# Down projection: engine split of the q = 6 evacuation, and the schedule of the last transposes and output stores

A Trainium2 kernel in Tile, reviewed for correctness before it was run.

## The reference

~~~python
import jax, jax.numpy as jnp
from jax import lax
import numpy as np
D_MODEL = 2048
BATCH = 1
SEQ = 512
DEPTH = 1
HEAD_DIM = 64
A_HEADS = 8
A_WIDTH = A_HEADS * HEAD_DIM
DILATED_PAIRS = ((128, 1), (512, 4), (2048, 16))
B_WIDTH = 512
CONV_WIDTH = 31
C_Q_HEADS = 16
C_KV_HEADS = 2
C_WIDTH = C_Q_HEADS * HEAD_DIM
C_WINDOW = 128
MIX_WIDTH = A_WIDTH + B_WIDTH + C_WIDTH
IN_WIDTHS = (A_WIDTH, A_WIDTH, A_WIDTH,
             B_WIDTH, B_WIDTH,
             C_WIDTH, C_KV_HEADS * HEAD_DIM, C_KV_HEADS * HEAD_DIM)
IN_WIDTH = sum(IN_WIDTHS)
D_FF = -(-(8 * D_MODEL) // (3 * 256)) * 256
BLOCK = 128
EPS = 1e-6
kernel_name = "hybrid_dilated_conformer_swa_sink_block"
def _rms_norm(x, g):
    xf = x.astype(jnp.float32)
    y = xf * lax.rsqrt(jnp.mean(xf * xf, axis=-1, keepdims=True) + EPS)
    return (y * g.astype(jnp.float32)).astype(x.dtype)
def _layer_norm(x, g, b):
    xf = x.astype(jnp.float32)
    mu = jnp.mean(xf, axis=-1, keepdims=True)
    var = jnp.mean(jnp.square(xf - mu), axis=-1, keepdims=True)
    y = (xf - mu) * lax.rsqrt(var + EPS)
    return (y * g.astype(jnp.float32) + b.astype(jnp.float32)).astype(x.dtype)
def _band_attention(q, k, v, max_dist, sinks=None):
    N, L, Hq, hd = q.shape
    Hk = k.shape[2]
    G = Hq // Hk
    blk = min(BLOCK, L)
    nb = -(-L // blk)
    Lp = nb * blk
    C = blk + max_dist
    qb = jnp.pad(q, ((0, 0), (0, Lp - L), (0, 0), (0, 0))).reshape(N, nb, blk, Hk, G, hd)
    kp = jnp.pad(k, ((0, 0), (max_dist, Lp - L), (0, 0), (0, 0)))
    vp = jnp.pad(v, ((0, 0), (max_dist, Lp - L), (0, 0), (0, 0)))
    idx = jnp.arange(nb)[:, None] * blk + jnp.arange(C)[None, :]
    kb = kp[:, idx]
    vb = vp[:, idx]
    s = jnp.einsum('nbqhgd,nbkhd->nbhgqk', qb, kb,
                   preferred_element_type=jnp.float32) * (hd ** -0.5)
    qpos = jnp.arange(nb)[:, None] * blk + jnp.arange(blk)[None, :]
    kpos = idx - max_dist
    dist = qpos[:, :, None] - kpos[:, None, :]
    valid = (dist >= 0) & (dist <= max_dist) & (kpos[:, None, :] >= 0)
    s = jnp.where(valid[None, :, None, None], s, -jnp.inf)
    m = jnp.max(s, axis=-1)
    if sinks is not None:
        sk = sinks.astype(jnp.float32).reshape(Hk, G)[None, None, :, :, None]
        m = jnp.maximum(m, sk)
    p = jnp.exp(s - m[..., None])
    denom = jnp.sum(p, axis=-1)
    if sinks is not None:
        denom = denom + jnp.exp(sk - m)
    o = jnp.einsum('nbhgqk,nbkhd->nbqhgd', p, vb.astype(jnp.float32))
    denom_t = jnp.transpose(denom, (0, 1, 4, 2, 3))
    o = o / denom_t[..., None]
    lse = jnp.transpose(m, (0, 1, 4, 2, 3)) + jnp.log(denom_t)
    o = o.reshape(N, Lp, Hq, hd)[:, :L]
    lse = lse.reshape(N, Lp, Hq)[:, :L]
    return o, lse
def _dilated_mixture(q, k, v):
    B, S, H, hd = q.shape
    outs, lses = [], []
    for (w, d) in DILATED_PAIRS:
        def to_res(t):
            return t.reshape(B, S // d, d, H, hd).transpose(0, 2, 1, 3, 4).reshape(B * d, S // d, H, hd)
        o, lse = _band_attention(to_res(q), to_res(k), to_res(v), w // d)
        outs.append(o.reshape(B, d, S // d, H, hd).transpose(0, 2, 1, 3, 4).reshape(B, S, H, hd))
        lses.append(lse.reshape(B, d, S // d, H).transpose(0, 2, 1, 3).reshape(B, S, H))
    wts = jax.nn.softmax(jnp.stack(lses, axis=0), axis=0)
    return jnp.einsum('cbsh,cbshd->bshd', wts, jnp.stack(outs, axis=0))
def _conformer_conv(u, gate, conv_w, conv_b, ln_g, ln_b):
    h = u * jax.nn.sigmoid(gate)
    C = h.shape[-1]
    y = lax.conv_general_dilated(h, conv_w[:, None, :].astype(h.dtype), window_strides=(1,),
                                 padding=[(CONV_WIDTH - 1, 0)],
                                 dimension_numbers=('NWC', 'WIO', 'NWC'),
                                 feature_group_count=C)
    y = y + conv_b
    return jax.nn.silu(_layer_norm(y, ln_g, ln_b))
def setup_inputs(seed: int = 0) -> dict:
    key = jax.random.key(seed)
    ks = jax.random.split(key, 17)
    f32 = jnp.float32
    nrm = lambda k, shp: jax.random.normal(k, shp, dtype=f32)
    return {
        "x": nrm(ks[0], (BATCH, SEQ, D_MODEL)),
        "norm1_g": 1.0 + 0.02 * nrm(ks[1], (DEPTH, D_MODEL)),
        "w_in": nrm(ks[2], (DEPTH, D_MODEL, IN_WIDTH)) * D_MODEL ** -0.5,
        "a_q_g": 1.0 + 0.02 * nrm(ks[3], (DEPTH, HEAD_DIM)),
        "a_k_g": 1.0 + 0.02 * nrm(ks[4], (DEPTH, HEAD_DIM)),
        "conv_w": nrm(ks[5], (DEPTH, CONV_WIDTH, B_WIDTH)) * CONV_WIDTH ** -0.5,
        "conv_b": 0.02 * nrm(ks[6], (DEPTH, B_WIDTH)),
        "conv_ln_g": 1.0 + 0.02 * nrm(ks[7], (DEPTH, B_WIDTH)),
        "conv_ln_b": 0.02 * nrm(ks[8], (DEPTH, B_WIDTH)),
        "c_q_g": 1.0 + 0.02 * nrm(ks[9], (DEPTH, HEAD_DIM)),
        "c_k_g": 1.0 + 0.02 * nrm(ks[10], (DEPTH, HEAD_DIM)),
        "c_sinks": 0.5 * nrm(ks[11], (DEPTH, C_Q_HEADS)),
        "w_out": nrm(ks[12], (DEPTH, MIX_WIDTH, D_MODEL)) * MIX_WIDTH ** -0.5,
        "norm2_g": 1.0 + 0.02 * nrm(ks[13], (DEPTH, D_MODEL)),
        "w_gate": nrm(ks[14], (DEPTH, D_MODEL, D_FF)) * D_MODEL ** -0.5,
        "w_up": nrm(ks[15], (DEPTH, D_MODEL, D_FF)) * D_MODEL ** -0.5,
        "w_down": nrm(ks[16], (DEPTH, D_FF, D_MODEL)) * D_FF ** -0.5,
    }
def reference(x, norm1_g, w_in, a_q_g, a_k_g, conv_w, conv_b, conv_ln_g, conv_ln_b,
              c_q_g, c_k_g, c_sinks, w_out, norm2_g, w_gate, w_up, w_down):
    B, S, _ = x.shape
    splits = [int(s) for s in np.cumsum(IN_WIDTHS)[:-1]]
    for l in range(DEPTH):
        h = _rms_norm(x, norm1_g[l])
        proj = h @ w_in[l]
        aq, ak, av, bu, bg, cq, ck, cv = jnp.split(proj, splits, axis=-1)
        aq = _rms_norm(aq.reshape(B, S, A_HEADS, HEAD_DIM), a_q_g[l])
        ak = _rms_norm(ak.reshape(B, S, A_HEADS, HEAD_DIM), a_k_g[l])
        av = av.reshape(B, S, A_HEADS, HEAD_DIM)
        out_a = _dilated_mixture(aq, ak, av).reshape(B, S, A_WIDTH)
        out_b = _conformer_conv(bu, bg, conv_w[l], conv_b[l], conv_ln_g[l], conv_ln_b[l])
        cq = _rms_norm(cq.reshape(B, S, C_Q_HEADS, HEAD_DIM), c_q_g[l])
        ck = _rms_norm(ck.reshape(B, S, C_KV_HEADS, HEAD_DIM), c_k_g[l])
        cv = cv.reshape(B, S, C_KV_HEADS, HEAD_DIM)
        out_c, _ = _band_attention(cq, ck, cv, C_WINDOW - 1, sinks=c_sinks[l])
        out_c = out_c.reshape(B, S, C_WIDTH)
        mix = jnp.concatenate([out_a.astype(x.dtype), out_b.astype(x.dtype),
                               out_c.astype(x.dtype)], axis=-1)
        x = x + mix @ w_out[l]
        h2 = _rms_norm(x, norm2_g[l])
        x = x + (jax.nn.silu(h2 @ w_gate[l]) * (h2 @ w_up[l])) @ w_down[l]
    return x
_drawn_inputs = setup_inputs
def setup_inputs(seed=0):
    import zlib
    import numpy as np
    out = dict(_drawn_inputs(seed))
    spreads = {}
    factors = {'norm1_g': 6.191,
     'a_q_g': 8.0,
     'a_k_g': 8.0,
     'conv_b': 17.287,
     'conv_ln_g': 35.366,
     'conv_ln_b': 36.42,
     'c_q_g': 8.0,
     'c_k_g': 8.0,
     'c_sinks': 200.0,
     'norm2_g': 12.438}
    for name, (base, spread) in spreads.items():
        noise = np.random.default_rng([zlib.crc32(name.encode()), seed]).standard_normal(out[name].shape)
        drawn = base * np.exp(spread * noise) if base else spread * noise
        out[name] = __import__('jax').numpy.asarray(drawn.astype(out[name].dtype))
    for name, factor in factors.items():
        out[name] = (out[name] * factor).astype(out[name].dtype)
    return out
~~~

## The kernel before

This version passed the check below.

Parts that the change does not touch are left out, as marked.

~~~python
from collections import defaultdict
from contextlib import ExitStack
import concourse.bass as bass
import concourse.tile as tile
from concourse import mybir
from concourse._compat import with_exitstack
from concourse.masks import make_identity
F32 = mybir.dt.float32
F32R = mybir.dt.float32r
BF16 = mybir.dt.bfloat16
I32 = mybir.dt.int32
AF = mybir.ActivationFunctionType
ALU = mybir.AluOpType
P = 128
T = 512
NT = T // P
D = 2048
KT = D // P
HD = 64
HALF = (slice(0, HD), slice(HD, 2 * HD))
EPS = 1e-6
BIG = -1.0e30
NF = 44
F_CHUNKS = [44]
N_IN = 30
HEAD4 = 4
TAPS = 31
NB = 4
OUT_ORDER = (list(range(16)), [n + o for n in range(6) for o in (0, 8)] + [6, 7, 14, 15])
TAP_TICKS = 1.9
TAP_PAUSE = (197, 211)
SD, VD, EV = 7, 4, 1
C_TICKS = (1, 6, 2, 2, 2, 3, 5, 1, 4)
A_TICKS = (0, 8, 2, 1, 3, 1, 3, 1, 2)
PROJ = ("bu0 bg0 bu1 bg1 cv ck cq0 bu2 cq3 cq1 cq5 bu3 cq2 bg2 cq7 "
        "bg3 ak2 cq4 ak0 av0 cq6 aq0 ak1 av1 aq1 av2 aq2 ak3 av3 aq3").split()
ROWS = "c0 c1 c2 c4 c5 c3 c7 c6 a0 a1 b2 b1 b0 b3 a2 a3".split()
N_SLOTS = 73
RAW_PLAIN = "22b sb 21a 22a 11 sa 12".split()
RAW_BUFS = 8
RAW_EARLY = 5
SPLIT_BUFS = 3
X_AHEAD = 8
SPLIT_AHEAD = 2
WARM = 8
ORDER = (7, 1, 4, 6, 5, 2, 3)
TH = T // 2
NJ = KT // 2
NP = NF // 2
FEED = 46
NBLOCKS = NP // 2
RANGES = ((0, 4), (4, 7), (7, 11), (11, 14), (14, 18), (18, 22))
DOWN = [((r + g) % 2, r) for r in range(len(RANGES)) for g in range(2)]
LAID = (1, 7, 5, 6, 2, 3, 4)
# ... lines 55 to 75 left out
def kernel_body(ctx: ExitStack, tc: tile.TileContext, xT, wi, wo, wgu, wd, cst_in, outT):
    nc = tc.nc
    cp = ctx.enter_context(tc.tile_pool(name="consts", bufs=1))
    wp = ctx.enter_context(tc.tile_pool(name="weights", bufs=1))
    sp = ctx.enter_context(tc.tile_pool(name="slots", bufs=N_SLOTS))
    ctx.enter_context(tc.manual_schedule())
    psum = {"tiles": ctx.enter_context(tc.tile_pool(name="tiles", bufs=2, space=bass.MemoryType.PSUM))}
    stack = []
    def open_banks(**pools):
# ... lines 85 to 87 left out
        for name, bufs in pools.items():
            psum[name] = stack[-1].enter_context(
                tc.tile_pool(name=f"{name}{len(pools)}", bufs=bufs, space=bass.MemoryType.PSUM))
    open_banks(banks=6)
    ticks = Ticks()
    def slot(name, dt=F32, cols=T):
        return sp.tile([P, cols], dt, name=name, tag="s")
    def bank(name, cols=T, pool="banks"):
        return psum[pool].tile([P, cols], F32, name=name, tag="b")
# ... lines 97 to 101 left out
    def take(buf, key, n=1024):
        assert buf not in held
        held[buf] = key
        raws[key] = (wp.tile([P, 1024], F32, name=f"w{key}", tag=f"raw{buf}", bufs=1), n)
# ... lines 106 to 113 left out
    def plus(to, a, b, n, buf=None):
        def go():
            out = take(buf, to, n) if buf else raws[to][0]
            nc.gpsimd.tensor_add(out[:, :n], raws[a][0][:, :n], raws[b][0][:, :n])
        return go
    def up_block(pair, m, half, j):
# ... lines 120 to 123 left out
    for n in range(2 * NBLOCKS):
        base = len(works)
        keys = {c: {k: (k, f"u{n}{c}") for k in ("11", "12", "21", "22", "s")} for c in "AB"}
        for k in ("21", "11", "22", "12"):
            for i, c in enumerate("AB"):
                entries.append((bufs[c]["s" if k == "12" else k], keys[c][k],
                                up_block(n // 2 * 2, 2 - int(k[0]), int(k[1]) - 1, n % 2 * 4 + 2 * i)))
        for i, c in enumerate("AB"):
            key = keys[c]
# ... lines 133 to 139 left out
        bufs = {c: {"21": b["22"], "11": b["21"], "s": b["s"], "22": b["11"]} for c, b in bufs.items()}
    def down_block(g, i, half, first, end):
        return bass.AP(tensor=wd.tensor, offset=wd.offset + ((8 * i + 4 * g) * P * NF + half * NP + first) * P,
                       ap=[[NF * P, P], [P * P * NF, 4], [1, (end - first) * P]])
    for t, (g, r) in enumerate(DOWN):
        first, end = RANGES[r]
        base = len(works)
        keys, size = {}, {}
        for c, (lo, hi) in {"A": (first, first + 2), "B": (first + 2, end)}.items():
            keys[c] = {k: (k, f"d{t}{c}") for k in ("11", "12", "21", "22", "s")}
            size[c] = 4 * P * (hi - lo)
            bufs[c]["12"] = bufs[c]["s"]
        for k in ("21A", "11A", "21B", "11B", "22A", "22B", "12A", "12B"):
            c = k[2]
            span = (first, first + 2) if c == "A" else (first + 2, end)
            entries.append((bufs[c][k[:2]], keys[c][k[:2]], [down_block(g, int(k[0]) - 1, int(k[1]) - 1, *span)]))
        def add(c, out, one, other, buf=None):
            return plus(keys[c][out], keys[c][one], keys[c][other], size[c], buf)
# ... lines 158 to 168 left out
    def pump(limit, most=99):
        while at["entry"] < len(entries) and len(raws) < limit and entries[at["entry"]][0] not in held and most:
            most -= 1
            buf, key, parts = entries[at["entry"]]
            size = [part.shape[-1] * (part.shape[1] if len(part.shape) == 3 else 1) for part in parts]
            t, o = take(buf, key, sum(size)), 0
            for part, n in zip(parts, size):
                to = t[:, o:o + n]
# ... lines 177 to 186 left out
    def split_up_to(i):
        while at["split"] <= min(i, len(works) - 1):
# ... lines 189 to 191 left out
            hi = wp.tile([P, 1024], F32R, name=f"wh{u}", tag="hi", bufs=SPLIT_BUFS)
            lo = wp.tile([P, 1024], F32R, name=f"wl{u}", tag="lo", bufs=SPLIT_BUFS)
            if eng == "moves":
                near = psum["high"].tile([P, 1024], F32R, name=f"wn{u}", tag="h")
                src = t[:, :n].rearrange("p (n f c) -> p f n c", n=4, c=P)
                by = lambda x: x[:, :n].rearrange("p (f n c) -> p f n c", n=4, c=P)
                nc.scalar.copy(by(near), src)
                nc.scalar.copy(by(hi), src)
                nc.vector.tensor_sub(by(lo), src, by(near).bitcast(F32))
            elif eng or "high" not in psum:
                eng = eng or nc.vector
                (nc.vector.tensor_copy if u == 0 else nc.scalar.copy)(hi[:, :n], t[:, :n])
                lows.append((eng.tensor_sub, lo[:, :n], t[:, :n], hi[:, :n].bitcast(F32)))
                if not late_lows:
                    lows_now()
            else:
                near = psum["high"].tile([P, 1024], F32R, name=f"wn{u}", tag="h")
                nc.scalar.copy(near[:, :n], t[:, :n])
                nc.scalar.copy(hi[:, :n], t[:, :n])
                lows.append((nc.vector.tensor_sub, lo[:, :n], t[:, :n], near[:, :n].bitcast(F32)))
                if not late_lows:
# ... lines 213 to 235 left out
    cst = cp.tile([P, C_ALL], F32, name="cst")
# ... lines 237 to 252 left out
    nhalf = cp.tile([P, 8], F32, name="nhalf")
    nc.vector.memset(nhalf, -0.5)
    early = cp.tile([P, 1], F32, name="early")
    nc.scalar.activation(early, nhalf[:, :1], AF.Square)
    ident = cp.tile([P, P], F32, name="ident")
    make_identity(nc, ident)
    ones = cp.tile([P, 1], F32, name="ones")
# ... lines 260 to 270 left out
    def small(name, cols=NT):
        return cp.tile([P, cols], F32, name=name, tag="small", bufs=8)
# ... lines 273 to 276 left out
    gqk = cp.tile([P, 2], F32, name="gqk")
    nsink = cp.tile([P, 16], F32, name="nsink")
    di = slot("di", I32)
    nc.gpsimd.iota(di, pattern=[[-1, T]], base=3 * P, channel_multiplier=1)
    di2 = slot("di2", I32)
    nc.gpsimd.iota(di2[:, :P], pattern=[[-1, P]], base=0, channel_multiplier=1)
    def masks():
        df, m4, r = slot("df"), slot("m4", I32), slot("r")
# ... lines 285 to 314 left out
    def token_scale(acc, n, name, b=None):
# ... lines 316 to 323 left out
        nc.vector.tensor_scalar(v, b, 1.0 / n, EPS, op0=ALU.mult, op1=ALU.add)
        nc.gpsimd.tensor_tensor(r, v, nhalf[:, :NT], op=ALU.pow)
        return v, r
    g4 = [bank(f"in{j}") for j in range(HEAD4)]
# ... lines 328 to 367 left out
    c64 = cp.tile([P, NT], F32, name="c64")
# ... lines 369 to 385 left out
    def spread_r1():
        b = spread(r1, "r1s")
        nc.scalar.copy(r1b, b)
    hconv, yconv = {}, {}
    def glu_u(j, b):
        hconv[j] = slot(f"bu{j}")
        nc.vector.tensor_mul(hconv[j], b, r1b)
    def glu(j, bg):
        t = slot(f"bg{j}")
        nc.vector.tensor_mul(t, bg, r1b)
        nc.scalar.activation(t, t, AF.Sigmoid)
        nc.gpsimd.tensor_mul(hconv[j], hconv[j], t)
    def tap(j, i):
        w = TAPS - 1 - i
# ... lines 400 to 415 left out
    def ln_split():
        s = ln.pop("s")
        one, hi, lo = slot("one", F32R, P), slot("lnh", F32R), slot("lnl", F32R)
        nc.vector.tensor_scalar(one, ident, 0.0, 1.0, op0=ALU.mult, op1=ALU.add)
        nc.scalar.copy(hi, s)
        nc.vector.tensor_sub(lo, s, hi.bitcast(F32))
        ln["s"] = one, hi, lo
# ... lines 423 to 442 left out
    def head_scales(b, name, then):
        raw = slot(name + "raw")
        nc.scalar.copy(raw, b)
        def square():
            sq = slot(name + "sq")
            nc.scalar.activation(sq, raw, AF.Square)
            ticks.after(1, total, sq)
        def total(sq):
            part = cp.tile([P, NT, NT], F32, name=name + "p", tag="hsp", bufs=3)
# ... lines 452 to 460 left out
        def back(d):
            t = cp.tile([P, 2, 2, NT], F32, name=name + "t", tag="hst", bufs=3)
            nc.sync.dma_start(t.rearrange("p h a b -> p (h a b)"), d)
            ticks.after(2, power, t)
        def power(t):
            r = cp.tile([P, NT, 2], F32, name=name + "r", tag="hsr", bufs=4)
            by_head = r.rearrange("p b h -> p h b")
            nc.gpsimd.tensor_add(by_head, t[:, :, 0], t[:, :, 1])
            nc.gpsimd.tensor_add(r, r, c64[:, :, None].to_broadcast([P, NT, 2]))
            nc.gpsimd.tensor_tensor(r, r, nhalf.rearrange("p (a b) -> p a b", b=2), op=ALU.pow)
            then(r)
        ticks.after(1, square)
        return raw
    def do_q(box, b, name):
# ... lines 475 to 482 left out
        def high():
            nc.scalar.copy(q[0], raw)
            nc.scalar.copy(q[1][one], raw[two])
            ticks.after(1, low)
        def low():
# ... lines 488 to 493 left out
    def do_k(box, b, name, gi):
# ... lines 495 to 498 left out
        def widen(r):
            wide = slot(name + "wide")
            nc.scalar.copy(wide.rearrange("p (a b c) -> p a b c", a=NT, b=2),
                           r[:, :, :, None].to_broadcast([P, NT, 2, HD]))
            ticks.after(1, flip, wide)
# ... lines 504 to 512 left out
        def high(k):
            hi = slot(f"{name}hi", F32R)
            nc.scalar.copy(hi, k)
            ticks.after(1, low, k, hi)
        def low(k, hi):
# ... lines 518 to 526 left out
    def do_v(box, b, name):
# ... lines 528 to 534 left out
        def high(src):
            box["v"] = [slot(f"{name}{h}", F32R).rearrange("p (a b c) -> p a b c", a=NT, b=2) for h in range(2)]
            for h in range(2):
                nc.scalar.copy(box["v"][h][:, :, h], src[:, :, h])
            ticks.after(1, low, src)
        def low(src):
# ... lines 541 to 544 left out
    UNITS = {
# ... lines 546 to 548 left out
    TBANKS = {
# ... lines 550 to 553 left out
    def attention(kind, box, mix, mi, heads):
# ... lines 555 to 560 left out
        def head(h):
            es = {}
            d = cp.tile([P, 4, NT], F32, name=f"{name}d{h}", tag="soft", bufs=6)
# ... lines 564 to 606 left out
            def packed_high(b):
                hi = slot(f"{name}hp{h}", F32R)
                nc.scalar.copy(hi, b)
                ticks.after(EV, packed_low, b, hi)
            def packed_low(b, hi):
# ... lines 612 to 615 left out
            def spread_out(src, parts, what):
                by = src.rearrange("p (i c) -> p i c", c=P)
                for t in range(2):
                    parts[t] = slot(f"{name}{what}{h}{t}", F32R)
                    to = parts[t].rearrange("p (i c) -> p i c", c=P)
                    nc.gpsimd.affine_select(to[:, :3:2], by[:, 2 * t:2 * t + 2], pattern=[[0, 2], [1, P]],
                                            compare_op=ALU.is_ge, fill=0.0, base=0, channel_multiplier=-1)
                    n = 2 - t
                    nc.gpsimd.affine_select(to[:, 1:2 * n:2], by[:, 2 * t + 1:2 * t + 1 + n], pattern=[[0, n], [-1, P]],
                                            compare_op=ALU.is_gt, fill=0.0, base=0, channel_multiplier=1)
            def top(u):
# ... lines 627 to 663 left out
            def high(t, b, o):
                ph[t] = slot(f"{name}ph{h}{t}", F32R)
                nc.scalar.copy(ph[t][:, :o], b[:, :o])
                ticks.after(EV, low, t, b, o)
            def low(t, b, o):
# ... lines 669 to 686 left out
            def out_high(b):
                if h == 0:
                    st["mix"] = slot(f"mix_{mi}")
                nc.scalar.copy(st["mix"][HALF[h]], b[HALF[1 - h]])
                ticks.after(EV, out_rows, b)
            def out_rows(b):
# ... lines 693 to 724 left out
    def split_mix(name):
        if name not in m_hi:
            m = mix.pop(name)
            hi, lo = slot(f"mh_{name}", F32R), slot(f"ml_{name}", F32R)
            nc.scalar.copy(hi, m)
            nc.vector.tensor_sub(lo, m, hi.bitcast(F32))
            m_hi[name], m_lo[name] = hi, lo
# ... lines 732 to 738 left out
    for n, (j, i) in enumerate(taps):
        t_ln = 3 + int(n * TAP_TICKS)
        if t_ln >= TAP_PAUSE[0]:
            t_ln += TAP_PAUSE[1] - TAP_PAUSE[0]
# ... lines 743 to 754 left out
    for name in PROJ[HEAD4:]:
# ... lines 756 to 760 left out
        if kind == "b":
            ticks.after(0, glu_u if what == "u" else glu, int(j), b)
            continue
        if kind == "c":
# ... lines 765 to 773 left out
        if what == "q":
            if kind == "a":
                boxes.pop(j)
            attention(kind, box, mix, kind + j, (int(j), int(j) + 8) if kind == "c" else None)
    b = box = boxes = shared = None
    x2 = {}
# ... lines 780 to 830 left out
    def high(j, srcs):
        for q, src in srcs:
            ops[q, j] = slot(f"h{q}_{j}", F32R)
            nc.scalar.copy(ops[q, j][:, :TH], src)
        ticks.after(1, low, j, srcs)
    def low(j, srcs):
# ... lines 837 to 874 left out
    def norm2():
        b = psum["high"].tile([P, 1024], F32, name="r2s", tag="h")[:, :NT]
        n2["r"] = token_scale(ssum2, D, "n2", b)[1]
    acts = {}
    od = {p: tc.dram_tile([P, 7 * T], F32, name=f"od{p}") for p in range(NP)}
    evacs, extras = [], []
    def by_turns(x):
        return x.rearrange("p (b a j) -> p b a j", a=2, j=32)
    def by_tiles(x):
        return x.rearrange("p (a b j) -> p b a j", a=2, j=32)
    flip = [1]
    def run(queue):
        for fn, *args in queue.pop(0) if queue else ():
            fn(*args)
    def later(n, fn, *args, queue=evacs):
        while len(queue) <= n:
            queue.append([])
        queue[n].append((fn, *args))
    def piece(p, at, src):
        for k in range(src.shape[-1] // TH):
            q, part = LAID[at + k], by_turns(src[:, k * TH:(k + 1) * TH])
            t = slot(f"a{q}_{p}", F32R)
            nc.scalar.copy(by_tiles(t[:, :TH]), part)
            later(1, rest, p, at + k, t, part)
    def rest(p, at, t, part):
        nc.gpsimd.tensor_sub(by_tiles(t[:, TH:]), part, by_tiles(t[:, :TH].bitcast(F32)))
        later(1, nc.sync.dma_start, od[p][:, at * T:(at + 1) * T], t.bitcast(F32), queue=extras)
    class Pair:
        def __init__(self, dram, p, n):
            self.dram, self.p, self.n = dram, p, n
            for at, fn in ((0, self.read_l), (2, self.read_r), (9, self.sums), (10, self.piece_r), (12, self.piece_l),
                           (13, self.sum4), (14, self.piece_a), (16, self.piece_4)):
                later(at, fn, queue=extras)
        def read(self, n, name):
            t = slot(f"p{self.p}{name}")
# ... lines 910 to 918 left out
        def sums(self):
            self.a = slot(f"p{self.p}a")
            (c11, c12), (c21, c22), (n1, n2) = halves(self.l), halves(self.r), halves(self.a)
            nc.gpsimd.tensor_sub(n1, c11, c12)
            nc.gpsimd.tensor_sub(c12, c12, c22)
            nc.gpsimd.tensor_sub(n2, c12, c11)
        def sum4(self):
            nc.gpsimd.tensor_add(self.r[:, :TH], self.a[:, TH:], self.r[:, :TH])
        def piece_l(self):
            piece(self.p, 0, self.l)
# ... lines 929 to 937 left out
    class Up:
        def __init__(self, n):
            self.n = n
        def product(self, q):
            banks = outs[:2]
            outs[:] = outs[2:] + banks
            for c in range(2):
                sums_now()
                run(evacs)
                wh, wl = next_unit()
                for a, b in enumerate(banks):
# ... lines 949 to 955 left out
                yield
                run(extras)
            later(0, self.done, self.first == 0, q, banks)
        def keep(self, i, k, a, b):
            t = self.c[i, k, a] = slot(f"b{self.n}c{i}{k}{a}")
# ... lines 961 to 966 left out
        def add(self, i, k, a, b):
# ... lines 968 to 970 left out
            else:
                nc.vector.scalar_tensor_tensor(t, b, self.scale(k, a), t, op0=ALU.mult, op1=ALU.add)
        def less(self, k, a, b):
            t = self.c[1, k, a]
            nc.vector.tensor_sub(t, t, b)
        def done(self, first, q, banks):
# ... lines 977 to 979 left out
            for a, b in enumerate(banks):
# ... lines 981 to 984 left out
                elif q == 4:
                    by(1, 0, a, b)
                elif q == 6:
                    by(0, 1, a, b)
                    self.less(0, a, b)
                    self.less(1, a, b)
                elif q == 5:
                    self.less(1, a, b)
                else:
                    self.add(0, q - 2, a, b)
            if first:
                return
            if q in (6, 5):
                later(1, self.gate, 6 - q, queue=extras)
            elif q == 2:
                self.dram = tc.dram_tile([T, T], F32, name=f"bd{self.n}")
            if q in (2, 3):
                later(0, self.weigh, q - 2)
                later(2, self.turn, q - 2)
                later(3, self.store, q - 2, queue=extras)
            if q == 3:
                first, every = (34, 20) if self.n == NBLOCKS - 1 else (5, 13)
                for at in range(2):
                    later(first + every * at, Pair, self.dram, 2 * self.n + at, at, queue=extras)
        def scale(self, k, a):
            i = 2 * k + a
            return n2["r"][:, i:i + 1]
        def gate(self, k):
            for a in range(2):
                t = self.c[1, k, a]
                nc.scalar.activation(t, t, AF.Silu, scale=self.scale(k, a))
        def weigh(self, k):
            for a in range(2):
                t = self.c[0, k, a]
                if not self.n:
                    nc.vector.tensor_scalar(t, t, self.scale(k, a), None, op0=ALU.mult)
                nc.gpsimd.tensor_mul(t, t, self.c[1, k, a])
        def turn(self, k):
            for a in range(2):
                nc.vector.transpose(self.c[1, k, a], self.c.pop((0, k, a)))
        def store(self, k):
            for a in range(2):
                i = 2 * k + a
                nc.sync.dma_start(self.dram[i * P:(i + 1) * P], self.c.pop((1, k, a)))
    y = {}
    SUMS = [(g, i, k, a) for g in range(2) for i in (1, 0) for k in range(2) for a in range(2)]
    x2t = {key: tc.dram_tile([P, T], F32, name="x2t" + "".join(map(str, key))) for key in SUMS}
    def turned(dram, key, part):
        g, i, k, a = key
        c, t = 1024 * i + 512 * g, 256 * k + 64 * part + 32 * a
        return dram[c:c + T, t:t + 32].rearrange("(b i) t -> i b t", i=32)
    def by_blocks(t, part):
        return t[32 * part:32 * part + 32].rearrange("p (b j) -> p b j", j=32)
    turns = {}
    def turn_x2(key):
        z = turns[key] = slot("z")
        for part in range(4):
            nc.sync.dma_start(by_blocks(z, part), turned(x2d, key, part))
    def turn_x2_now(key):
        t = slot("zt")
        nc.vector.transpose(t, turns.pop(key))
        later(1, nc.sync.dma_start, x2t[key], t, queue=extras)
    feed = []
    for key in ORDER:
        feed += [(key, j) for j in range(*RANGES[0][:2])]
        feed += [n for n in SUMS if n[0] == DOWN[0][0] and n[1] == (key == 7)] if key in (1, 7) else []
    feed += [n for n in SUMS if n[0] != DOWN[0][0]]
    feed += [(q, j) for r in RANGES[1:] for q in ORDER for j in range(*r)]
    def load_next(n, limit=99):
        while feed and n and len(acts) < limit:
            key = feed.pop(0)
            n -= 1
            if len(key) == 4:
                y[key] = slot("y")
                nc.sync.dma_start(y[key], x2t[key])
            else:
                q, j = key
                acts[key] = slot(f"a{q}_{j}", F32R)
                at = LAID.index(q)
                nc.sync.dma_start(acts[key].bitcast(F32), od[j][:, at * T:(at + 1) * T])
    for n in range(NBLOCKS):
        blk = Up(n)
        for blk.first in (0, 4):
            for i, q in enumerate(ORDER):
                for c, _ in enumerate(blk.product(q)):
                    at_unit = (7 if blk.first else 0) * 2 + 2 * i + c
                    if ticks.due and at_unit % 2:
                        ticks.tick()
                    if n == 0 and at_unit == 12:
                        norm2()
                    if 1 <= n <= 8 and at_unit in (9, 23):
                        key = SUMS[2 * n - 2 + at_unit // 16]
                        turn_x2(key)
                        later(6, turn_x2_now, key)
                    if n == NBLOCKS - 1 and at_unit > 3:
                        load_next(1 + at_unit % 2)
                if n == NBLOCKS - 1:
                    for j in range(4):
                        ops.pop((q, blk.first + j))
    pairs_out = {}
    BACK = {(1, 0, 0): ("22", "A"), (1, 1, 1): ("22", "B"), (1, 1, 0): ("21", "A"), (1, 0, 1): ("21", "B"),
            (0, 1, 0): ("s", "A"), (0, 1, 1): ("s", "B"), (0, 0, 0): ("22", "A"), (0, 0, 1): ("22", "B")}
    def turn_back(key, lo=0, hi=T):
        g, i, k, a = key
        if (g, i, k) not in pairs_out:
            name, c = BACK[g, i, k]
            pairs_out[g, i, k] = wp.tile([P, 1024], F32, name=f"z{g}{i}{k}", tag=f"raw{final_bufs[c][name]}", bufs=1)
        z = pairs_out[g, i, k].rearrange("p (b a j) -> p a b j", a=2, j=32)[:, a, lo // 32:hi // 32]
        nc.vector.transpose(z, y[key][:, lo:hi].rearrange("p (b j) -> p b j", j=32))
        if hi == T:
            y.pop(key)
    def put(g, i, k, lo=0, hi=T, engs=(nc.sync,)):
        out, z = outT.rearrange("n p t -> (n p) t"), pairs_out[g, i, k]
        c = 1024 * i + 512 * g
        for part in range(4):
            to = out[c + lo:c + hi, 256 * k + 64 * part:256 * k + 64 * part + 64]
            engs[part % len(engs)].dma_start(to.rearrange("(b i) t -> i b t", i=32),
                                             z[32 * part:32 * part + 32, 2 * lo:2 * hi].rearrange("p (b j) -> p b j", j=64))
    class Down:
        def __init__(self, t):
            self.t, (self.g, r) = t, DOWN[t]
            self.pairs = range(*RANGES[r])
            self.drops = t % 2 == 1
            self.final = r == len(RANGES) - 1
            self.end = t == len(DOWN) - 1
        def product(self, k, q):
            banks = outs[:2]
            outs[:] = outs[2:] + banks
            fresh = q in (7, 1, 5, 2)
            tail = self.end and k == 6
            units = []
            for c in range(2):
                sums_now()
                run(evacs)
                units.append((next_unit(), list(enumerate(self.pairs[2 * c:2 * c + 2]))))
                if not tail:
                    for a in range(2):
                        self.multiply(q, banks[a], units[c:], a, 0, T, c == 0 and fresh, c == 1)
                    load_next(1, FEED)
                    run(extras)
            if tail:
                out = banks + outs[:1]
                sides = psum["high"].tile([P, 2, T], F32, name="sides", tag="h")
                last = [slot(f"end{c}")[:, :TH].rearrange("p (b a j) -> p b a j", a=2, j=32) for c in range(2)]
                def turn(a):
                    src = y[self.sum(0, 1, a)]
                    for c in range(2):
                        nc.tensor.transpose(sides[:, c, a * P:(a + 1) * P], src[:, TH + c * P:TH + (c + 1) * P], ident)
                    for c in range(2):
                        eng, copy = ((nc.vector, nc.vector.tensor_copy), (nc.scalar, nc.scalar.copy))[c if a else 1]
                        copy(last[c][:, :, a], sides[:, c, a * P:(a + 1) * P].rearrange("p (b j) -> p b j", j=32))
                for n, (a, lo, hi) in enumerate(((0, 0, T), (1, 0, TH), (1, TH, T))):
                    if n == 2:
                        turn(0)
                    self.multiply(q, out[n], units, a, lo, hi, True, True)
                    if n == 0:
                        for b in range(2):
                            turn_back(self.sum(0, 0, b))
                        put(self.g, 0, 0)
                    t = y[self.sum(0, 1, a)][:, lo:hi]
                    nc.vector.tensor_add(t, t, out[n][:, lo:hi])
                    if n < 2:
                        turn_back(self.sum(0, 1, a), 0, TH)
                    if n == 1:
                        put(self.g, 0, 1, 0, TH)
                turn(1)
                for c in range(2):
                    to = 512 * self.g + TH + c * P
                    nc.sync.dma_start(outT.rearrange("n p t -> (n p) t")[to:to + P, TH:], last[c].rearrange("p b a j -> p (b a j)"))
                return
            if self.drops:
                for j in self.pairs:
                    acts.pop((q, j))
            later(0, self.done, q, banks)
        def multiply(self, q, b, units, a, lo, hi, start, stop):
            high, low = slice(a * P, (a + 1) * P), slice(TH + a * P, TH + (a + 1) * P)
            for (wh, wl), pairs in units:
                for f, j in pairs:
                    x, s = acts[q, j], slice(f * T + lo, f * T + hi)
                    last = stop and pairs is units[-1][1] and f == len(pairs) - 1
                    nc.tensor.matmul(b[:, lo:hi], x[:, high], wh[:, s], start=start, stop=False, skip_group_check=True)
                    nc.tensor.matmul(b[:, lo:hi], x[:, high], wl[:, s], start=False, stop=False, skip_group_check=True)
                    nc.tensor.matmul(b[:, lo:hi], x[:, low], wh[:, s], start=False, stop=last, skip_group_check=True)
                    start = False
        def sum(self, i, k, a):
            return self.g, i, k, a
        def add(self, i, k, a, src, eng=nc.vector, op="tensor_add"):
            t = y[self.sum(i, k, a)]
            getattr(eng, op)(t, t, src)
        def less(self, i, k, a, src, eng=nc.vector):
            self.add(i, k, a, src, eng, "tensor_sub")
        def done(self, q, banks):
            for a, b in enumerate(banks):
                if q == 7:
                    self.add(1, 1, a, b)
                elif q == 1:
                    self.add(0, 0, a, b)
                elif q == 4:
                    self.add(1, 0, a, b)
                elif q == 6:
                    u = slot(f"d{self.t}u{a}")
                    nc.scalar.copy(u, b)
                    later(a, self.less, 1, 1, a, u, nc.gpsimd)
                    self.less(1, 0, a, b)
                    self.add(0, 1, a, b)
                elif q == 5:
                    self.less(1, 1, a, b)
                    if self.end:
                        self.add(0, 1, a, b)
                elif q == 2 and self.end:
                    t = slot(f"last{a}")
                    nc.scalar.copy(t, b)
                    self.add(0, 0, a, t, nc.gpsimd)
                else:
                    self.add(0, q - 2, a, b)
            if self.end and q in (6, 5):
                for a in range(2):
                    later(a, turn_back, self.sum(1, int(q == 5), a))
                later(2, put, self.g, 1, int(q == 5))
            if q == 3 and self.final:
                for n, (i, k) in enumerate(((0, 0), (1, 1), (1, 0), (0, 1))):
                    for a in range(2):
                        later(4 + 2 * n + a, turn_back, self.sum(i, k, a))
                    later(2 * n + 6, put, self.g, i, k, queue=extras)
    for t in range(len(DOWN)):
        blk = Down(t)
        for k, q in enumerate(ORDER):
            blk.product(k, q)
    while evacs or extras:
        run(evacs)
        run(extras)
    ticks.drain()
def _layout(i):
    import numpy as np
    f = {k: np.asarray(v) for k, v in i.items()}
    x = f["x"][0]
    xT = np.ascontiguousarray(x.T).reshape(KT, P, T)
    w = f["w_in"][0].reshape(KT, P, -1)
    at = {"a": {"q": 0, "k": 512, "v": 1024}, "b": {"u": 1536, "g": 2048}, "c": {"k": 3584, "v": 3712}}
    tiles = []
    for name in PROJ:
        kind, what, j = name[0], name[1], int(name[2:] or 0)
        if kind + what == "cq":
            o = 2560 + HD * j
            tiles.append([*range(o, o + HD), *range(o + 8 * HD, o + 9 * HD)])
        else:
            o = at[kind][what] + P * j
            tiles.append(range(o, o + P))
    cols = np.concatenate([np.asarray(list(t)) for t in tiles])
    w = w[:, :, cols].reshape(KT, P, N_IN, P)
    head = w[:, :, :HEAD4].reshape(8, 2, P, HEAD4, P).transpose(0, 2, 1, 3, 4).reshape(8, P, 1024)
    rest = w[:, :, HEAD4:].reshape(2, 8, P, N_IN - HEAD4, P).transpose(3, 0, 2, 1, 4).reshape(-1, P, 1024)
    wi = np.concatenate([head, rest])
    rows = []
    for name in ROWS:
        kind, j = name[0], int(name[1:])
        if kind == "c":
            o = 1024 + HD * j
            rows += [*range(o, o + HD), *range(o + 8 * HD, o + 9 * HD)]
        else:
            o = (512 if kind == "b" else 0) + P * j
            rows += range(o, o + P)
    wo = f["w_out"][0][np.asarray(rows)].reshape(2, 8, P, KT, P)
    wo = np.ascontiguousarray(wo.transpose(3, 0, 2, 1, 4)).reshape(2 * KT, P, 1024)
    gu = [f[n][0].reshape(2, 8, P, NF, P).transpose(3, 0, 2, 1, 4) for n in ("w_gate", "w_up")]
    wgu = np.ascontiguousarray(np.stack(gu, axis=1)).reshape(4 * NF, P, 1024)
    wd, at = [], 0
    for n in F_CHUNKS:
        part = f["w_down"][0][at * P:(at + n) * P].reshape(n, P, KT, P)
        wd.append(part.transpose(2, 1, 0, 3).reshape(-1))
        at += n
    wd = np.concatenate(wd).reshape(NF * P, D)
    def per_channel(v, n):
        return v.reshape(n, P).T
    def per_dim(v):
        return np.tile(v, 2)[:, None]
    cst = np.concatenate([
        per_channel(f["norm1_g"][0], KT), per_channel(f["norm2_g"][0], KT),
        f["conv_w"][0].T.reshape(NB, P, TAPS).transpose(1, 0, 2).reshape(P, NB * TAPS),
        per_channel(f["conv_b"][0], NB), per_channel(f["conv_ln_g"][0], NB), per_channel(f["conv_ln_b"][0], NB),
        per_dim(f["a_q_g"][0]), per_dim(f["a_k_g"][0]), per_dim(f["c_q_g"][0]), per_dim(f["c_k_g"][0]),
        np.broadcast_to(f["c_sinks"][0], (P, 16)),
    ], axis=1)
    assert cst.shape == (P, C_ALL)
    return {"xT": xT, "wi": wi, "wo": wo, "wgu": wgu, "wd": wd, "cst": np.ascontiguousarray(cst)}
def kernel(**inputs):
    import numpy as np
    import concourse.bacc as bacc
    from concourse.bass_utils import run_bass_kernel_spmd
    arrays = {f"in_{n}": np.ascontiguousarray(a) for n, a in _layout(inputs).items()}
    nc = bacc.Bacc("TRN2", target_bir_lowering=False, num_devices=1)
    args = [nc.dram_tensor(n, a.shape, mybir.dt.from_np(a.dtype), kind="ExternalInput").ap()
            for n, a in arrays.items()]
    out = nc.dram_tensor("out_T", (KT, P, T), F32, kind="ExternalOutput").ap()
    with tile.TileContext(nc) as tc:
        kernel_body(tc, *args, out)
    r = run_bass_kernel_spmd(nc, [arrays], core_ids=[0])
    got = r.results[0]["out_T"].reshape(D, T)
    return np.ascontiguousarray(got.T).reshape(1, T, D)
~~~

## The change

The change rebalances the evacuation of product 6 in the down projection. The (1,1) partial sum is now subtracted from PSUM by VectorE at once. The (1,0) subtraction goes through a ScalarE copy and GpSimd, except in the last block, where VectorE does it directly because that sum is about to be stored. The final transposes and output stores are also queued earlier, so the last DMAs overlap more of the remaining matmuls.

~~~diff
--- before.py
+++ after.py
@@ -1181,13 +1181,16 @@
                     self.add(0, 0, a, b)
                 elif q == 4:
                     self.add(1, 0, a, b)
                 elif q == 6:
-                    u = slot(f"d{self.t}u{a}")
-                    nc.scalar.copy(u, b)
-                    later(a, self.less, 1, 1, a, u, nc.gpsimd)
-                    self.less(1, 0, a, b)
+                    self.less(1, 1, a, b)
                     self.add(0, 1, a, b)
+                    if self.end:
+                        self.less(1, 0, a, b)
+                    else:
+                        u = slot(f"d{self.t}u{a}")
+                        nc.scalar.copy(u, b)
+                        later(a, self.less, 1, 0, a, u, nc.gpsimd)
                 elif q == 5:
                     self.less(1, 1, a, b)
                     if self.end:
                         self.add(0, 1, a, b)
@@ -1199,14 +1202,14 @@
                     self.add(0, q - 2, a, b)
             if self.end and q in (6, 5):
                 for a in range(2):
                     later(a, turn_back, self.sum(1, int(q == 5), a))
-                later(2, put, self.g, 1, int(q == 5))
+                later(1, put, self.g, 1, int(q == 5), queue=extras if q == 6 else evacs)
             if q == 3 and self.final:
                 for n, (i, k) in enumerate(((0, 0), (1, 1), (1, 0), (0, 1))):
                     for a in range(2):
-                        later(4 + 2 * n + a, turn_back, self.sum(i, k, a))
-                    later(2 * n + 6, put, self.g, i, k, queue=extras)
+                        later((2, 3, 6, 7)[n] + a, turn_back, self.sum(i, k, a))
+                    later((4, 5, 8, 9)[n], put, self.g, i, k, queue=extras)
     for t in range(len(DOWN)):
         blk = Down(t)
         for k, q in enumerate(ORDER):
             blk.product(k, q)
~~~

## The check

The check is the build for the chip, then a run in the instruction-level simulator with its race detector on. The run must end, and the outputs must be finite and agree with the reference within bounds. The ways it can end:

A. it passes
B. a data race: two accesses to the same memory (SBUF, PSUM or DRAM) that nothing orders, a PSUM bank conflict among them
C. a semaphore race: a wait that different increments can meet, or an increment or clear that is not ordered with a wait and can change what the wait sees
D. deadlock or hang: instructions wait on each other for ever, whether the build finds the cycle, the simulator stops, or the run times out
E. NaN or inf turns up in an output or on the way
F. wrong values: finite, but they differ from the reference by more than the check allows
G. a read of memory that was never written or still holds another tile's data, or an access out of bounds
H. the build refuses the kernel: no space, an operand or instruction that the hardware rules do not allow, or a check of the builder such as low-precision accumulation
I. the chip stops the program with an error

## The review, before the run

The queue arithmetic of the stores carries the most risk, so it comes first.

**How the queues count.** `run` pops index 0 before it calls anything. A `later(n, ...)` made inside `done` therefore counts from the next `run(evacs)`. Each unit c of `Down.product` executes `run(evacs)` near its start and, except in the tail product, `run(extras)` last. Call the unit in which `done` runs step 0. Index n of `evacs` then runs at the start of step n+1, and index n of `extras` runs at the end of step n.

**Final sums, q == 3 of t = 10.**

| n | transposes, evacs index | start of step | put, extras index | end of step |
|---|---|---|---|---|
| 0 | 2, 3 | 3, 4 | 4 | 4 |
| 1 | 3, 4 | 4, 5 | 5 | 5 |
| 2 | 6, 7 | 7, 8 | 8 | 8 |
| 3 | 7, 8 | 8, 9 | 9 | 9 |

Each store follows both of its transposes.

**q == 5 of the last block.** The transposes are at evacs 0 and 1, and the put is at evacs 1. It is appended after the a = 1 transpose in the same list, so this is in order.

**q == 6 of the last block (t = 11, g = 0).**
- `done(6)` runs at the start of product 5, c = 0, which is step 0.
- `later(a, turn_back, ...)` places a = 0 at step 1 (product 5, c = 1) and a = 1 at step 2 (product 2, c = 0).
- `later(1, put, ..., queue=extras if q == 6 else evacs)` places the store at the end of step 1.
- The store is therefore traced before the a = 1 transpose. The old code used evacs index 2, which is step 3.

**What that store reads.** `pairs_out[0, 1, 0]` is a fresh [P, 1024] tile on a raw weight buffer (`BACK` gives "s", "A"). `turn_back` writes only `[:, a]` of the `p (b a j)` view, which is alternate groups of 32 columns. `put` reads `z[32 * part:32 * part + 32, 2 * lo:2 * hi]`, all 1024 columns.

At the store, the 512 columns of a = 1 have not been written in this tile. They still hold the buffer's previous weight tile. Tile orders by trace order: the DMA waits for the a = 0 transpose, and the a = 1 transpose then waits for the DMA. No semaphore can supply the missing data. The simulator refuses this DMA's read of bytes that belong to an earlier tile. Without that refusal, output channels 1024–1535 would carry weights in the second 32 tokens of each 64-token group of tokens 0–255.

**Race.** None is expected here. The slot's first write waits for the old tile's release, and the later write waits on the DMA read.

**Slots.** The earlier transposes need raw buffers "22" and "21" released sooner. Assuming the usual operand order, "22" A is split for unit 4 at step 2 with its sums by step 3. "21" A is split for unit 8 at step 6. The new times 3/4 and 7/8 then just fit. The hidden lines with the sums and late lows could break this, so some build deadlock risk remains. The `u` slots number no more than before.

**PSUM.** Outside the last block, VectorE and ScalarE both read the q = 6 banks, as before, and Tile serialises accesses to the same bank. The next writer, fresh product 2, is ordered by the same tracking.

**Algebra.** (1,1) and (1,0) each still lose the q = 6 bank once, and (0,1) still gains it once. In the last block `less(1, 0)` is issued before its transposes. In other blocks the GpSimd subtraction lands one or two steps later, before the next q = 4 add to that sum. At t = 10 it also precedes the transpose of (1,0). Only the engine and the time of these subtractions change.

**Shapes and dtypes.** These are unchanged. GpSimd still reads the SBUF copy `u`, never PSUM.

**Least trusted place.** The `extras` index of the q == 6 store deserves the least trust. It is one step short, since index 2 would follow both transposes.

A 6%, B 2%, C 1%, D 6%, E 2%, F 7%, G 74%, H 1%, I 1%

Forecast: G

## The result

The version read memory that it had not written, or went out of bounds.

~~~text
RuntimeError: Attempt to read data for sbuf tensor z010_17693 (id: 2769) accessed memory that's potentially conflicting with
  - w('12', 'd11A')_17453 (line 105, id: 2743)
~~~

## The repair

A later version passed the same check. Against the failing version:

~~~diff
--- before.py
+++ after.py
@@ -1197,19 +1197,19 @@
                 elif q == 2 and self.end:
                     t = slot(f"last{a}")
                     nc.scalar.copy(t, b)
                     self.add(0, 0, a, t, nc.gpsimd)
                 else:
                     self.add(0, q - 2, a, b)
             if self.end and q in (6, 5):
                 for a in range(2):
                     later(a, turn_back, self.sum(1, int(q == 5), a))
-                later(1, put, self.g, 1, int(q == 5), queue=extras if q == 6 else evacs)
+                later(2 if q == 6 else 1, put, self.g, 1, int(q == 5), queue=extras if q == 6 else evacs)
             if q == 3 and self.final:
                 for n, (i, k) in enumerate(((0, 0), (1, 1), (1, 0), (0, 1))):
                     for a in range(2):
                         later((2, 3, 6, 7)[n] + a, turn_back, self.sum(i, k, a))
                     later((4, 5, 8, 9)[n], put, self.g, i, k, queue=extras)
     for t in range(len(DOWN)):
         blk = Down(t)
         for k, q in enumerate(ORDER):
             blk.product(k, q)
~~~

## Why

The fault is the queue index of one store. In `Down.done`, the changed line reads `later(1, put, self.g, 1, int(q == 5), queue=extras if q == 6 else evacs)`. For q == 6 in the last block it queues the store one unit too early.

**How the queues count.** `run` executes `queue.pop(0)` before it calls the entries, so index 0 of a later request belongs to the next run of that queue. In `Down.product` each unit c calls `run(evacs)` near its start and, except in the tail product (`self.end and k == 6`), `run(extras)` at its end. `done` is itself called from `run(evacs)`. Call that unit step 0. An `evacs` entry at index n then runs at the start of step n+1, and an `extras` entry at index n runs at the end of step n. An `extras` index therefore runs before the same `evacs` index.

**The order at t = 11.** `DOWN` gives this block g = 0. In `ORDER`, product 5 follows product 6, and product 2 follows product 5. `done` for q = 6 therefore runs in product 5, c = 0, which is step 0.

1. `later(a, turn_back, self.sum(1, int(q == 5), a))` puts a = 0 at `evacs` index 0, the start of step 1.
2. The store sits at `extras` index 1, the end of step 1.
3. The transpose for a = 1 sits at `evacs` index 1, the start of step 2.

So the code issues `put` between the two transposes.

**Why that is an unwritten read.** `turn_back` takes a new tile named `f"z{g}{i}{k}"`, here z010. `BACK[0, 1, 0]` is `("s", "A")`, so z010 lies on raw buffer `final_bufs["A"]["s"]`. Each call writes only `[:, a]` of the `p (b a j)` view, which is half of the 1024 columns. `put` reads `2 * lo:2 * hi`, which is columns 0 to 1023. The a = 1 half still belongs to the tile that held the buffer before.

The message names that tile as `w('12', 'd11A')`. The code agrees: `bufs[c]["12"] = bufs[c]["s"]` assigns the "12" quarter of chunk A of block 11 to the "s" buffer. `put` is the only code shown that reads z010. Tile orders accesses as the code issues them, so no wait could bring in a write that comes later.

The version before used `evacs` index 2, the start of step 3, after both transposes.

**The repair.** `later(2 if q == 6 else 1, ...)` moves the q == 6 store to `extras` index 2, the end of step 2, after the a = 1 transpose at the start of that step. Both halves are then written before the read. This cures the fault and does not merely silence the check.

For q == 5 the index stays 1 in `evacs`. There the store is appended to the same list behind the a = 1 transpose.

The repaired version keeps the new engine split for q == 6 and the new indices `(2, 3, 6, 7)` and `(4, 5, 8, 9)`, and it passed. Those lines have nothing to do with the fault. In them each store's `extras` index is at least one above the `evacs` index of its last transpose.

**Not settled.** The message does not say which of the four DMAs in `put` raised it, or which bytes it touched first. The lines that form sums in the raw buffers are left out, so the exact contents of the stale half are not known.

## On a chip

Yes, it would do harm, though no chip run is shown: the DMA would send the stale half of the buffer to output channels 1024–1535, in the second 32 tokens of each 64-token group of tokens 0–255. Nothing in the code stores that tile again after the a = 1 transpose, so the wrong values would stay. This rests on the kernel's code alone.

## The review in hindsight

The forecast and the cause were both right. The deciding step was to write down when each queue runs relative to `done`: "index n of `evacs` then runs at the start of step n+1, and index n of `extras` runs at the end of step n". Applied to the q == 6 store, that put `put` at the end of step 1 and the a = 1 transpose at the start of step 2.

The review then compared what was written, `[:, a]`, with what was read, all 1024 columns. It named the same tile that the tool names, z010 on the "s" buffer of A. It also separated this from a race, because Tile follows the order in which the code issues accesses. Its remark that "index 2 would follow both transposes" is the repair that passed.

Its checks of the q == 3 table and of the q == 5 store also held, since the repair left those indices alone and the version passed.

## What to carry to other kernels

When a change moves a deferred call from one work queue to another, recount its index against the place where each queue is run; the same number can mean an earlier moment. For every tile written in parts, list all the partial writes and check that each reader is issued after the last write to the part it reads. Tile orders accesses as the code issues them, so a store issued too early reads the buffer's old contents and no wait will correct it.
